# A change to a kernel

A Trainium2 kernel in raw Bass. Each change is traced through the code before it is run; then its result is given, and at the end why.

## The inputs

From the reference program:

~~~python
D_MODEL = 1024
BATCH = 1
SEQ = 512
DEPTH = 2
EPS = 1e-6
NEG_INF = -1e30
FORCED_SCORE = 1e9
NSA_HEADS = 8
NSA_KV_GROUPS = 2
NSA_HEAD_DIM = 64
CMP_BLOCK = 32
CMP_STRIDE = 16
CMP_HIDDEN = 256
SEL_BLOCK = 64
SEL_TOP_N = 16
WINDOW = 512
NSA_Q_BLOCK = 64
MLA_HEADS = 8
MLA_Q_RANK = 256
MLA_KV_RANK = 128
MLA_NOPE_DIM = 64
MLA_ROPE_DIM = 32
MLA_V_DIM = 64
ROPE_THETA = 10000.0
ATTN_Q_BLOCK = 128
REL_BUCKETS = 32
REL_MAX_DIST = 128
CONV_WIDTH = 3
D_FF = 2816
N_EXPERTS = 8
TOP_K = 2
D_FF_EXPERT = 1408
MOE_ROW_BLOCK = 256
NSA_Q_W = NSA_HEADS * NSA_HEAD_DIM
NSA_KV_W = NSA_KV_GROUPS * NSA_HEAD_DIM
NSA_GATE_W = NSA_HEADS * 3
EVEN_IN_SIZES = (NSA_Q_W,) + (NSA_KV_W,) * 6 + (NSA_GATE_W, MLA_Q_RANK, MLA_KV_RANK, MLA_ROPE_DIM)
EVEN_IN_W = sum(EVEN_IN_SIZES)
MIX_OUT_W = NSA_HEADS * NSA_HEAD_DIM + MLA_HEADS * MLA_V_DIM
CHUNK = 64
SSM_WIDTH = D_MODEL // 4
SSM_GROUP = 16
SSM_GROUPS = SSM_WIDTH // SSM_GROUP
SSM_STATE = 64
GMLP_WIDTH = D_MODEL // 4
def setup_inputs(seed=0):
    out = dict(first_inputs(seed))
    for name, value in second_inputs(seed + 1).items():
        if name != "x":
            out[name + "_2"] = value
    return out
def setup_inputs(seed=0):
    import zlib
    import numpy as np
    out = dict(_drawn_inputs(seed))
    spreads = {}
    factors = {'nsa_q_norm': 7.212,
     'nsa_k_norm': 3.805,
     'nsa_cmp_pos': 2.939,
     'mla_cq_norm': 3.705,
     'mla_ckv_norm': 3.895,
     'mla_q_norm': 4.744,
     'mla_k_norm': 5.407,
     'moe_b_router': 3.222,
     'attn_norm_g_2': 3.213,
     'ssm_a_re_2': 64.0,
     'ssm_a_im_2': 38.568,
     'ssm_log_dt_2': 40.048,
     'ssm_b_re_2': 53.88,
     'ssm_b_im_2': 53.64,
     'ssm_c_re_2': 54.096,
     'ssm_c_im_2': 54.704,
     'ssm_b_glu_2': 64.0,
     'gmlp_v_g_2': 8.0,
     'gmlp_b_s_2': 7.371,
     'q_norm_g_2': 8.0,
     'k_norm_g_2': 8.0,
     'lambda_k2_2': 3.829,
     'subln_g_2': 40.933,
     'ffn_norm_g_2': 4.272,
     'conv_b_2': 4.24}
    for name, (base, spread) in spreads.items():
        noise = np.random.default_rng([zlib.crc32(name.encode()), seed]).standard_normal(out[name].shape)
        drawn = base * np.exp(spread * noise) if base else spread * noise
        out[name] = jnp.asarray(drawn.astype(out[name].dtype))
    for name, factor in factors.items():
        out[name] = (out[name] * factor).astype(out[name].dtype)
    return out
~~~

## The kernel

This version passes the check below. Parts that the changes do not touch are left out, as marked.

~~~python
import math
from contextlib import ExitStack
import numpy as np
import concourse.bass as bass
from concourse import mybir
F32 = mybir.dt.float32
F32R = mybir.dt.float32r
I32 = mybir.dt.int32
U32 = mybir.dt.uint32
ALU = mybir.AluOpType
AXIS = mybir.AxisListType
ACT = mybir.ActivationFunctionType
P = 128
T = 512
# ... lines 15 to 36 left out
RUN = P // 32
RUNS = T // RUN
# ... lines 39 to 44 left out
HELD_SLOTS = 2
UNITS_LATE = 4 * NT
SLOTS = 5
# ... lines 48 to 67 left out
        at, w = CONST[name]
# ... lines 69 to 120 left out
def build(nc, A, out, upto=99):
    ctx = ExitStack()
    with ctx:
# ... lines 124 to 130 left out
        ring = sb("ring", SLOTS * SLOT)
        turns = ExitStack()
        turns.close()
        hid_r = turns.enter_context(nc.sbuf_tensor("hid_parts", [P, 2 * KE * T], F32R))
# ... lines 135 to 145 left out
        arena = sb("arena", 26880)
# ... lines 147 to 162 left out
        def region(base, *dims):
            n = int(np.prod(dims))
            ap = arena[:, base:base + n]
            if len(dims) == 2:
                return ap.rearrange("p (a b) -> p a b", a=dims[0])
            return ap
# ... lines 169 to 202 left out
        pT_buf = region(SCR + 6 * T, 2, T)
        rp = region(18688, 2, T)
        rq = region(18688 + 2 * T, 2, T)
        rp2 = region(SCR + 5 * T, 3, T)
        rq2 = region(18688 + 4096 - 2 * T, 2, T)
        hid = region(0, KF, T)
        sg = region(SCR, 2, T)
        acc = region(SCR, 4, T)
        gg = region(SCR + 4 * T, 2, T)
        cs = region(SCR, 2, T)
        cu = region(SCR + 2 * T, 2, T)
        cacc = region(SCR + 4 * T, 2, T)
        hid_hi = hid_r[:, 0:KE * T].rearrange("p (k t) -> p k t", k=KE)
        hid_lo = hid_r[:, KE * T:2 * KE * T].rearrange("p (k t) -> p k t", k=KE)
        mix_hi, mix_lo = hid_hi, hid_lo
        unit_buf = unit_r[:, :].rearrange("p (u a n) -> p u a n", u=UNITS, a=2)
        unscaled = region(21504, 2, T)
        rows_in = region(0, 4, D)
        rows_out = region(4 * D, 2, D)
        sgE = region(6 * D, 2, CAP)
        zero_rows = region(21504, D)
        got = region(15360, 8, D)
        y_hi, y_lo = (y_r[:, 2 * D * a:2 * D * (a + 1)].rearrange("p (b d) -> p b d", b=2) for a in range(2))
        slotT = slot_r.rearrange("p (b t) -> p b t", b=2)
        xg = region(6 * D + 640, KD, CAP)
        hidE = region(6 * D + 1920, KE, CAP)
        yT = region(6 * D + 3680, KD, CAP)
        xn4 = region(11264, NT, D)
        onehot = {0: region(6 * D + 3680, NT, CAP), NE - 1: region(11264, NT, CAP)}
        u_runs = region(0, 8, RUNS)
        ugv = region(1024, NT, T)
        qD = region(3072, 4, T)
# ... lines 235 to 240 stand in the diff
        dead = CONST["cosm"][0]
        s5_tabs = [[cst[:, dead:dead + T], region(11264, T), region(11776, T)],
                   [region(14336, T), region(14848, T), region(26368, T)]]
        s5_in = [region(at, 4, 3 * P) for at in (9216, 22784)]
        s5_out = [region(at, 4, 4 * P) for at in (12288, 24320)]
        z_re, z_im, z_sum = (xnT[:, i, :] for i in range(3))
        turned = [xnT[:, 3 + i, :] for i in range(3)]
        out_parts = [xnT[:, 6, :], xnT[:, 7, :], krT[:, :]]
        s5_wide = region(15360, 2, D)
        s5_turned = region(17408, 8, 3 * P)
        s5_b = region(20480, 2, 256)
        s5_c = region(20992, 2, 256)
        c_runs = region(21504, 2, 8 * 160).rearrange("p m (j n) -> p m j n", j=8)
        b_last = [region(24064 + T * l, 2, 256).rearrange("p m (j n) -> p m j n", j=8) for l in range(L2)]
        b_tmp = region(25088, 4, P)
        c_tmp = region(15360, 4, 256)
        c_dif = region(16384, 8, P)
        intra = cst[:, CONST["cosm"][0]:CONST["cosm"][0] + 8 * P].rearrange("p (j n) -> p j n", j=8)
        tab_cos, tab_sin, tab_dif, tab_neg, tab_sum = (region(15360 + D * m, 8, RUNS) for m in range(5))
        tab_tmp = region(20480, 2, 512)
        wn = krT[:, :].rearrange("p (a b) -> p a b", a=4)
        wT = wT_buf[:, :].rearrange("p (a b) -> p a b", a=4)
        vn = held[:, 0:2, :].rearrange("p a (b n) -> p (a b) n", b=2)
        dead = CONST["bandm"][0]
        vgain = cst[:, dead:dead + 256]
        lamrow = cst[:, dead + 256:dead + 512].rearrange("p (a b) -> p a b", a=4)
        dead = CONST["cosm"][0] + 6 * P
        subg = cst[:, dead:dead + P]
        lamjunk = cst[:, dead + P:dead + 2 * P]
        sgl = region(11264, 2, T)
        _s = [0]
        def small_cols(n, of=small):
# ... lines 273 to 312 left out
        def S(name):
            if name not in made:
                made[name] = ctx.enter_context(nc.semaphore(name))
            return made[name]
        bank_filled = [S(f"bank_filled{i}") for i in range(BANKS)]
        bank_drained = [S(f"bank_drained{i}") for i in range(BANKS)]
        slot_landed = [S(f"slot_landed{i}") for i in range(SLOTS)]
        over_filled = [S(f"over_filled{i}") for i in range(BANKS)]
        over_drained = [S(f"over_drained{i}") for i in range(BANKS)]
        over_landed = [S(f"over_landed{i}") for i in range(SLOTS)]
        number = {}
        tiles = {False: 0, True: 0}
        chunks, over_chunks = [], []
        landed, landed_over = [0] * SLOTS, [0] * SLOTS
# ... lines 327 to 337 left out
        def wait_drained(eng, key):
            eng.wait_ge(drained_sem(key), number[key] // BANKS + 1)
        rows = []
        col = {}
        def add_rows(name, n, parts):
            col[name] = sum(r[0] for r in rows)
            rows.append((n, parts))
# ... lines 345 to 393 left out
        for h in range(8):
            groups1.append(group(f"mq{h}", 1, QK, T, "mean96", [vcol("mla_q_norm")], [None], "m", qm[0:QK, h, :]))
        for h in range(8):
            groups1.append(group(f"mk{h}", 1, QK, T, "mean96", [vcol("mla_k_norm")], [None], "m", km[0:QK, h, :]))
        def groups2(l):
            g = []
            for h in range(4):
                g.append(group(f"dq{h}", 1, P, T, "mean64", [vcol("q_norm_g_2", l)], [None], "d", qD[:, h, :]))
                g.append(group(f"dk{h}", 1, P, T, "mean64", [vcol("k_norm_g_2", l)], [None], "d", kD[:, h, :]))
# ... lines 403 to 405 left out
        def nsa_units(g):
            made_units = []
            for h in range(4 * g, 4 * g + 4):
                for b, kind in enumerate(("cmp", "sel", "win")):
                    made_units.append(dict(
# ... lines 411 to 413 left out
                            [kc_stack[:, g, a, :] for a in range(2)] if kind == "cmp" else
                            [k_stack[:, a, 0 if kind == "sel" else 1, 0:n] for a in range(2)]),
                        v=lambda kt, w, kind=kind: (vc[0:w, :] if kind == "cmp" else
                                                    vsw[0:w, kt, (0 if kind == "sel" else P):][:, 0:P]),
                        dst=lambda t, h=h: otok[:, t, h * 64:h * 64 + 64]))
            return made_units
        mla_units = []
        for h in range(8):
            mla_units.append(dict(
                kind="mla", h=h, first=True, vw=P, at=64 * (h % 2), w=64,
                q=lambda t, h=h: qm[0:QK, h, t * P:(t + 1) * P],
                k=lambda n, h=h: [km[0:QK, h, 0:n]],
                v=lambda kt, w, h=h: vm[:, kt, P * (h // 2):P * (h // 2) + P],
                dst=lambda t, h=h: otok[:, t, 512 + h * 64:512 + h * 64 + 64]))
        units1 = nsa_units(0) + mla_units + nsa_units(1)
        steps = {"a1": (0, [(u, t) for u in units1 for t in range(NT)])}
        def bias_of(u, t):
            n = keys_of(u, t)
            if u["kind"] == "cmp":
                at = T - P + NC - P * t
                return band[:, u["h"], at:at + 16 * (n - 1) + 1:16]
            if u["kind"] in ("sel", "win"):
                return band[:, u["h"], T - n:T]
            return c("bandm")[:, T - n:T]
        NORMS = ["ev_mix", "ev_ffn", "od_mix", "od_ffn", "at0", "ff0", "at1", "ff1"]
        norm_gain = {"ev_mix": ("ev_mix_norm", 0), "ev_ffn": ("ev_ffn_norm", 0), "od_mix": ("od_mix_norm", 0),
                     "od_ffn": ("od_ffn_norm", 0), "at0": ("attn_norm_g_2", 0), "at1": ("attn_norm_g_2", 8),
                     "ff0": ("ffn_norm_g_2", 0), "ff1": ("ffn_norm_g_2", 8)}
        norm_after = {"ev_ffn": "out1", "od_mix": "ffn1", "od_ffn": "out_od", "at0": f"moe{NE - 1}",
                      "ff0": "out2_0", "at1": "ffn2_0", "ff1": "out2_1"}
        WHOLE_NORMS = ["ev_mix", "od_ffn"]
        SPLIT_NORMS = ["ev_ffn", "od_mix", "at0", "ff0", "at1", "ff1"]
        units = []
# ... lines 447 to 452 stand in the diff
                     8: "out2_1"}.get(upto, "ffn2_1")
        def xn_of(s, t):
            return xn4[:, t, :] if s == "od_ffn" else xn[:, t % 2, :]
        norm_of = {norm_after[s]: s for s in SPLIT_NORMS if s != "at0"}
        def rstd_rows(s):
            return region(10752, T) if s in ("at0", "at1") else krT[:, :]
        x_in = [S(f"x_in{t}") for t in range(NT)]
        block = ctx.enter_context(nc.Block())
        @block.tensor
        def _(pe):
            def claim(key):
                n = tiles[over(key)]
                tiles[over(key)] += 1
                assert key not in number, key
                number[key] = n
                if n >= BANKS:
                    pe.wait_ge(drained_sem(key), n // BANKS)
                return psum[n % BANKS]
            def fill(ins, key):
                ins.then_inc(filled_sem(key)[0], 1)
            slot_at, users = [0, 0], [{}, {}]
            narrow = [False]
            def take_slot(parts, o):
                n = SLOTS - HELD_SLOTS if narrow[0] and not o else SLOTS
                slot = slot_at[o] if slot_at[o] < n else 0
                slot_at[o] = slot + 1
                entry = [slot, parts, None, users[o].get(slot)]
                users[o][slot] = entry
                (over_chunks if o else chunks).append(entry)
                (landed_over if o else landed)[slot] += 16 * len(parts)
                return slot
            def chunk(*parts, over=False):
                slot = take_slot(parts, over)
# ... lines 486 to 488 left out
            def split_chunk(stage, *parts, order=(0, 1, 2, 3)):
# ... lines 490 to 492 left out
                for a in order[0:size // UNIT]:
                    mine.append(len(units))
                    units.append([stage, ring[:, slot * SLOT + a * UNIT:slot * SLOT + (a + 1) * UNIT],
                                  (slot_landed[slot], landed[slot]), None])
                chunks[-1][2] = (S("units_split"), len(units))
# ... lines 498 to 629 left out
            def release_by(key, back=1):
                (over_chunks if over(key) else chunks)[-back][2] = filled_sem(key)
# ... lines 632 to 656 left out
            def normed(groups, tag, mm, between=None):
                raw_n = []
                for i in range(len(groups) + 2):
                    if between and i == len(groups):
                        between(i, 0)
                    if i < len(groups):
                        mm(groups[i])
                        raw_n.append(sq_at[0])
# ... lines 665 to 736 left out
            def tmajor(s, kh, lhs, W, c0=0, halves=2):
                for n in range(halves):
                    ps = [claim(("dn", s, n, t)) for t in range(NT)]
                    for k0 in range(0, kh, 4):
# ... lines 741 to 749 left out
                        if k0 + kn < kh:
# ... lines 751 to 754 left out
                            (over_chunks if o else chunks)[-1][2] = (sem, used[o])
# ... lines 756 to 775 left out
            def mm1(g):
# ... lines 777 to 805 left out
                elif name == "kw":
                    ks_w = mm1.w
                    ks_chunk = len(chunks) - 1
# ... lines 809 to 822 left out
                    chunks[ks_chunk][2] = filled_sem(key)
# ... lines 824 to 832 left out
                elif name == "kc":
                    for kv in range(2):
                        ps = [claim(("ch", kv, m)) for m in range(2)]
                        pe.wait_ge(S("blocks_ready"), 4 * (kv + 1))
                        for a in range(2):
# ... lines 838 to 846 left out
                            if a == 0:
                                used[0] += 1
                                ins.then_inc(S("rows_used"), 1)
                                chunks[-1][2] = (S("rows_used"), used[0])
# ... lines 851 to 905 left out
            tmajor3("out1", "out1", KD, mix_hi, mix_lo, A["ev_w_out"][0])
# ... lines 907 to 1015 left out
            for e in range(NE):
# ... lines 1017 to 1022 left out
                for m0 in range(0, KD, PER_BANK):
                    ps = claim(("yt", e, m0))
                    for m in range(m0, min(KD, m0 + PER_BANK)):
# ... lines 1026 to 1029 left out
                        if m + 1 < min(KD, m0 + PER_BANK):
                            used[0] += 1
                            ins.then_inc(S("rows_used"), 1)
                            chunks[-1][2] = (S("rows_used"), used[0])
# ... lines 1034 to 1044 left out
            before_over.append(len(chunks))
# ... lines 1046 to 1058 left out
            for l in range(L2):
# ... lines 1060 to 1065 left out
                s5_loads.append((len(chunks), l, 0))
# ... lines 1067 to 1091 left out
                def state_out(a):
                    ps = claim(("yp", l, a))
# ... lines 1094 to 1102 left out
                    fill(ins, ("yp", l, a))
# ... lines 1104 to 1157 left out
                    elif i == 8 and end:
                        attend(6)
                wait_drained(pe, ("u", l, 1))
                wait_drained(pe, ("dn", f"vd{l}", 0, NT - 1))
                normed(groups2(l), f"g2_{l}", mm2, between)
                s5_loads.append((len(chunks), l, 1))
                state_in(0)
                attend(7)
                attend(8)
                state_in(1)
                for m in range(9, UNITS_LATE + 1):
                    attend(m)
                    if m == 9:
                        state_out(0)
                    for k in TURN_AFTER.get(m, ()):
                        turn_tile(k)
                    if m == 13:
                        state_out(1)
                def glu():
                    w = chunk((0, 2, 256, A["ssm_w_glu_2"][l]))
                    pe.wait_ge(S("yg_ready"), 2 * (l + 1))
                    for m in range(2):
                        ps = claim(("glu", l, m))
                        for k in range(2):
                            ins = pe.matmul(ps[:, :], w[:, k * 256 + m * P:k * 256 + (m + 1) * P], yg[:, k, :],
                                            start=k == 0, stop=k == 1)
                        fill(ins, ("glu", l, m))
                    release_by(("glu", l, 1))
                def after_k(k):
                    if k == 5:
                        turn_tile(7)
                    if k == 6:
                        glu()
# ... lines 1191 to 1196 stand in the diff
                        rows=((4, 5, 6, 7), (2, 3, 0, 1)), after_k=after_k)
                if upto <= 6 + 2 * l:
                    return
                ffn3(f"ff{l}", f"ffn2_{l}", A["w_up_2"][l][:, 0:FF], A["w_up_2"][l][:, FF:2 * FF], A["w_down_2"][l],
                     f"ff{l}")
                if upto <= 7 + 2 * l:
                    return
        @block.sync
        def _(sp):
            for t in range(NT):
                sp.dma_start(x[:, t, :], A["x"][0, t * P:(t + 1) * P, :]).then_inc(x_in[t], 16)
            def load(queue, n, sems):
                slot, parts, _, earlier = queue[n]
                if earlier:
                    sp.wait_ge(*earlier[2])
                for part in parts:
                    at, kn, w, src = part[:4]
                    pitch = part[4] if len(part) > 4 else w
                    base = slot * SLOT + at
                    if pitch == w:
                        dst = ring[:, base:base + kn * w].rearrange("p (k n) -> p k n", k=kn)
                    else:
                        dst = ring[:, slot * SLOT:slot * SLOT + kn * pitch].rearrange(
                            "p (k n) -> p k n", k=kn)[:, :, at:at + w]
                    sp.dma_start(dst, src.rearrange("(k p) n -> p k n", p=P)).then_inc(sems[slot], 16)
            def load_tab(l, a, m):
                sp.dma_start(s5_tabs[a][m], s5_dram[l, a, :, m * T:(m + 1) * T])\
                  .then_inc(s5_landed["half1" if a else "tabs0"], 16)
            def load_in(l, a):
                at = S5_TABS
                sp.dma_start(s5_in[a], s5_dram[l, a, :, at:at + S5_IN].rearrange("p (j n) -> p j n", j=4))\
                  .then_inc(s5_landed["half1" if a else "in0"], 16)
            def load_out(l, a):
                at = S5_TABS + S5_IN
                sp.dma_start(s5_out[a], s5_dram[l, a, :, at:at + S5_OUT].rearrange("p (j n) -> p j n", j=4))\
                  .then_inc(s5_landed["half1" if a else "out0"], 16)
            def load_s5(l, late):
                tag = f"g2_{l}"
                if not late:
                    wait_filled(sp, ("u", l, 0))
                    sp.wait_ge(S(f"mats_stored{l}"), 16 * 8)
                    sp.wait_ge(S(f"intra_stored{l}"), 16 * 2)
                    sp.wait_ge(S(f"tabs_stored{l}"), 16 * 6)
                    load_in(l, 0)
                    load_tab(l, 0, 0)
                    return
                wait_drained(sp, (tag, "dk3", "raw", 0))
                load_tab(l, 0, 1)
                load_tab(l, 0, 2)
                load_out(l, 0)
                wait_filled(sp, (tag, "dk3", "ms"))
                load_in(l, 1)
                load_tab(l, 1, 0)
                load_tab(l, 1, 1)
# ... lines 1251 to 1257 stand in the diff
                    with sp.If(n_tokens > CAP):
                        for q in range(n - SLOTS, n):
                            sp.wait_ge(*chunks[q][2])
                        for q in range(len(over_chunks)):
                            load(over_chunks, q, over_landed)
                        for t in range(NT):
                            wait_drained(sp, ("dn", f"over{NE - 1}", 1, t))
                for at, l, late in s5_loads:
                    if at == n:
                        load_s5(l, late)
                if n < len(chunks):
                    load(chunks, n, slot_landed)
                if n == 0:
                    sp.dma_start(cst[:, EARLY:], A["constants"][:, EARLY:]).then_inc(S("tables_in"), 16)
            for t in range(NT):
                wait_drained(sp, ("dn", last_down, 1, t))
                sp.dma_start(out[0, t * P:(t + 1) * P, :], x[:, t, :]).then_inc(S("out_written"), 16)
            sp.wait_ge(S("out_written"), 16 * NT)
        @block.scalar
        def _(act):
            n_link = [0]
            def link(ins):
                n_link[0] += 1
                ins.then_inc(S("act_chain"), 1)
                act.wait_ge(S("act_chain"), n_link[0])
            def drain(ins, key):
                ins.then_inc(drained_sem(key), 1)
            act.dma_start(cst[:, 0:EARLY], A["constants"][:, 0:EARLY]).then_inc(S("consts_in"), 16)
            act.wait_ge(S("rowbuf_clear"), 1)
            for dst, src in first_rows:
                act.dma_start(dst, src).then_inc(S("first_rows_in"), 16)
            def ln_exp_table():
                act.preload_act_table_set("natural_log_exp_and_others")
            def norm_stage(s):
# ... lines 1292 to 1295 left out
                def scaled(t):
                    act.activation(xn_of(s, t), x[:, t, :], ACT.Copy, scale=rstd[:, t:t + 1])\
# ... lines 1298 to 1317 left out
            def rstd_and_rows(s, last, bias):
# ... lines 1319 to 1324 left out
                drain(act.activation(rstd_rows(s), ps[:, :], ACT.Copy), ("rb", s))
# ... lines 1326 to 1349 left out
            def round_tile(dst):
                src = whole[:, rounded[0] % 2, :]
                rounded[0] += 1
                act.activation(dst, src, ACT.Copy).then_inc(S("tile_rounded"), 1)
            def round_input(s, t, half):
                name, g0 = norm_gain[s]
                ps = wait_filled(act, ("nt", s, t, half))
                for k in range(4):
                    ins = act.activation(x_hi[:, 4 * half + k, t * P:(t + 1) * P], ps[:, k * P:(k + 1) * P], ACT.Copy,
# ... lines 1359 to 1398 left out
            def attention(stage, first=-2, end=None):
                base, todo = steps[stage]
                for i in range(first, len(todo) if end is None else end):
# ... lines 1402 to 1411 left out
                    if 0 <= i + 1 < len(todo):
# ... lines 1413 to 1420 left out
                        drain(act.activation(pT_buf[0:w, j % 2, 0:kts * P], ps[0:w, 0:kts * P], ACT.Copy), ("T", j))
            def turn_mix(s, tiles, first):
                for t in range(NT):
                    for half in range((tiles + 3) // 4):
# ... lines 1425 to 1427 left out
                        act.activation(mix_hi[:, k0:k0 + n, t * P:(t + 1) * P],
                                       ps[:, 0:n * P].rearrange("p (k q) -> p k q", k=n), ACT.Copy)\
                           .then_inc(S("rows_rounded"), 1)
            norm_stage("ev_mix")
            def pre1(g):
                if g["name"] == "q1":
                    for a, w in ((0, 512), (512, REV - 512)):
                        ps = wait_filled(act, ("t5", a))
                        drain(act.activation(t5rows[0:HN, a:a + w], ps[0:HN, 0:w], ACT.Copy), ("t5", a))
# ... lines 1437 to 1445 left out
                if g["name"] == "kw":
                    for kv in range(2):
                        for gr in range(2):
# ... lines 1449 to 1451 left out
                            act.activation(z[0:64, :], ps[0:64, :], ACT.Copy)
                            drain(act.activation(z[64:128, 0:T - 1], ps[64:128, 1:T], ACT.Copy), key)
                elif g["name"] == "cq":
                    for t in range(NT):
                        ps = wait_filled(act, ("vs", t))
                        act.activation(vsw[:, t, :], ps[:, 0:256], ACT.Copy)
                        drain(act.activation(gat[:, t * 24:(t + 1) * 24], ps[:, 256:280], ACT.Sigmoid), ("vs", t))
                elif g["name"] == "kc":
                    ps = wait_filled(act, ("kr",))
                    drain(act.activation(krT[64:96, :], ps[64:96, :], ACT.Copy), ("kr",))
# ... lines 1462 to 1466 left out
                elif g["name"] == "mq0":
                    ps = wait_filled(act, ("vcr",))
                    drain(act.activation(vc[0:NC, :], ps[0:NC, 0:P], ACT.Copy), ("vcr",))
            normed(groups1, "g1", pre1)
            for t in range(NT):
                ps = wait_filled(act, ("vm", t))
                drain(act.activation(vm[:, t, :], ps[:, :], ACT.Copy), ("vm", t))
# ... lines 1474 to 1480 left out
            def silu_pairs(s, n_pairs, buf=sg, width=T, between=None, at=0):
                for j in range(n_pairs):
# ... lines 1483 to 1487 left out
                    pair_keys.append(("up", s, j, 1))
# ... lines 1489 to 1525 left out
            def gather(e):
                for k0 in range(0, KD, PER_BANK):
                    ps = wait_filled(act, ("xg", e, k0))
                    for k in range(k0, min(KD, k0 + PER_BANK)):
                        ins = act.activation(xg[:, k, :], ps[:, (k - k0) * CAP:(k - k0 + 1) * CAP], ACT.Copy,
# ... lines 1531 to 1543 left out
            def turn_y(e, half):
                cols = slice(half * 512, (half + 1) * 512)
                if e == NE - 1:
                    for b, w in ((0, P), (1, TAIL)):
# ... lines 1548 to 1550 left out
                        act.activation(y_hi[0:w, b, cols], ps[0:w, :], ACT.Copy).then_inc(S("y_rounded"), 1)
# ... lines 1552 to 1554 left out
                for b, w in ((0, P), (1, TAIL)):
                    key = ("yb", e, half, b)
                    ps = wait_filled(act, key)
                    drain(act.activation(rows_out[0:w, b, cols], ps[0:w, :], ACT.Copy), key)
# ... lines 1559 to 1563 left out
            def turn_s5(q):
                if q == 2:
                    act.wait_ge(S("mats_stored0"), 16 * 8)
                for i in range(4):
                    key = ("s5x", q, i)
                    ps = wait_filled(act, key)
                    if q % 2:
                        for k in range(4):
                            ins = act.activation(c_runs[:, i // 2, 4 * (i % 2) + k, 0:32],
                                                 ps[:, k * 160:k * 160 + 32], ACT.Copy)
                    else:
                        ins = act.activation(s5_turned[:, 4 * (i % 2):4 * (i % 2) + 4, (i // 2) * P:(i // 2 + 1) * P],
                                             ps[:, :].rearrange("p (a b) -> p a b", a=4), ACT.Copy)
                    drain(ins, key)
            def place_intra(l):
# ... lines 1579 to 1581 left out
                for a in range(2):
                    ps = wait_filled(act, ("s5g", l, a))
                    for s in range(RUN):
                        rows = slice(32 * s, 32 * s + 32)
                        ins = act.activation(intra[rows, 4 * a:4 * a + 4, 32 * s:P],
                                             ps[rows, :].rearrange("p (j n) -> p j n", j=4)[:, :, 0:P - 32 * s], ACT.Copy)
                    drain(ins, ("s5g", l, a))
            gather(0)
            for e in range(NE):
# ... lines 1591 to 1593 left out
                for m0 in range(0, KD, PER_BANK):
                    n = min(KD, m0 + PER_BANK) - m0
                    ps = wait_filled(act, ("yt", e, m0))
                    drain(act.activation(yT[:, m0:m0 + n, :], ps[:, 0:n * CAP].rearrange("p (k n) -> p k n", k=n),
                                         ACT.Copy), ("yt", e, m0))
# ... lines 1599 to 1603 left out
                elif e == S5_ROUNDS:
                    for b, w in ((0, P), (1, TAIL)):
# ... lines 1606 to 1608 left out
                        drain(act.activation(slotT[0:w, b, :], ps[0:w, :], ACT.Copy), ("oh", b))
# ... lines 1610 to 1622 left out
            for l in range(L2):
                (norm_added if l else norm_results)(f"at{l}")
                act.wait_ge(S("rstd_ready"), SPLIT_NORMS.index(f"at{l}") + 1)
                def take_rows(s, dst):
                    for t in range(NT):
                        key = ("dn", s, 0, t)
                        ps = wait_filled(act, key)
                        drain(act.activation(dst[:, t, :], ps[:, :], ACT.Copy, scale=rstd[:, t:t + 1]), key)
# ... lines 1631 to 1639 left out
                drain(act.activation(wT, ps[:, :].rearrange("p (a b) -> p a b", a=4), ACT.Copy), ("wt", l))
# ... lines 1641 to 1650 left out
                def scale_map(m):
                    n = P * (m % NT + 1)
                    s_, at = 2 * (m % 3) + 1, 2 * (m % 4) + 1
                    act.wait_ge(S("ratio_ready"), UNITS_LATE * l + m + 1)
                    act.activation(late_p[:, s_, 0:n], late_p[:, s_, 0:n], ACT.Copy, scale=coef[:, at:at + 1])\
                       .then_inc(S("map_scaled"), 1)
                def copy_turned(m):
                    n = P * (m % NT + 1)
                    if m >= 2:
                        wait_filled(act, ("O2", l, m - 2))
                    ps = wait_filled(act, ("T2", l, m))
                    drain(act.activation(late_pT[:, m % 2, 0:n], ps[:, 0:n], ACT.Copy), ("T2", l, m))
                def take_values(m):
                    h, t = divmod(m, NT)
                    at = 2 * (m % 4)
                    ps = wait_filled(act, ("O2", l, m))
                    if m:
                        wait_drained(act, ("O2", l, m - 1))
                    act.activation(qD[:, h, t * P:(t + 1) * P], ps[:, 0:P], ACT.Copy, scale=coef[:, at:at + 1])
                    drain(act.activation(lamjunk, ps[:, 0:P], ACT.Square, scale=coef[:, at:at + 1],
                                         accum_out=sub_s[:, m:m + 1]), ("O2", l, m))
                    if t == NT - 1:
                        wait_drained(act, ("O2", l, m))
                        cols = slice(4 * h, 4 * h + 4)
                        link(act.activation(sub_l[:, cols], sub_s[:, cols], ACT.Ln, scale=1.0 / P, bias=c("eps")))
                        act.activation(sub_r[:, cols], sub_l[:, cols], ACT.Exp, scale=-0.5).then_inc(S("sub_rms"), 1)
                def attend(i):
                    if i + 2 < UNITS_LATE:
                        probs(i + 2)
                    if 0 <= i + 1 < UNITS_LATE:
                        scale_map(i + 1)
                    if 0 <= i < UNITS_LATE:
                        copy_turned(i)
                    if i >= 1:
                        take_values(i - 1)
# ... lines 1686 to 1696 stand in the diff
                    ps = wait_filled(act, ("mt", l, k))
                    act.activation(mix_hi[:, k, :], ps[:, :], ACT.Copy).then_inc(S("rows_rounded"), 1)
                def between(i, end):
                    if 4 <= i < 8:
                        attend(2 * i - 10 + end)
                    elif i == 8 and end:
                        attend(6)
                normed(groups2(l), f"g2_{l}", lambda g: None, between)
                attend(7)
# ... lines 1706 to 1717 stand in the diff
                    ps = wait_filled(act, ("glu", l, m))
                    drain(act.activation(sgl[:, m, :], ps[:, :], ACT.Sigmoid, bias=vcol("ssm_b_glu_2", 2 * l + m)),
# ... lines 1720 to 1726 stand in the diff
                for half in range(2):
                    a0, a1 = KE * half, KE * (half + 1)
                    for j in range(a0, a1 + 1):
                        if j < a1:
                            n = KF * l + j
                            for a in range(2):
                                wait_drained(act, ("up", f"ffn2_{l}", j, a))
                                if n >= 2:
                                    act.wait_ge(S("gated"), n - 1)
                                f = 22 * a + j
                                act.activation(acc[:, 2 * a + n % 2, :], unscaled[:, a, :], ACT.Identity,
                                               scale=vcol("conv_w_2", 132 * l + 88 + f),
                                               bias=vcol("conv_b_2", 44 * l + f)).then_inc(S("tap2_done"), 1)
                            act.wait_ge(S("taps_done"), 2 * n + 1)
                            act.activation(gg[:, n % 2, :], acc[:, n % 2, :], ACT.Gelu_apprx_tanh)\
                               .then_inc(S("gelu_done"), 1)
                        if j > a0:
                            act.wait_ge(S("gated"), KF * l + j)
                            round_tile(hid_hi[:, (j - 1) % KE, :])
                if upto <= 7 + 2 * l:
                    return
        @block.gpsimd
        def _(pool):
            pool.memset(rowbuf, 0.0).then_inc(S("rowbuf_clear"), 1)
            pool.wait_ge(S("rowbuf_clear"), 1)
            pool.memset(relb[32:33, :], 1.0).then_inc(S("rowbuf_clear"), 1)
            for dst, src in later_rows:
                pool.dma_start(dst, src).then_inc(S("rows_in"), 16)
            pool.dma_start(relb[0:32, :], A["rel_bias"]).then_inc(S("rel_in"), 16)
            pool.dma_start(t5hot[0:33, :], A["t5_table"]).then_inc(S("rel_in"), 16)
            rope_n = [0]
            split_n = [0]
            def split(stage, most=None):
                while split_n[0] < len(units) and units[split_n[0]][0] == stage and most != 0:
# ... lines 1761 to 1770 left out
                    pool.tensor_tensor(lo, raw, hi.bitcast(F32), ALU.subtract).then_inc(S("units_split"), 1)
# ... lines 1772 to 1792 left out
            def part_heads(src, at, w):
# ... lines 1794 to 1800 left out
                pool.tensor_tensor(lo, src, hi.bitcast(F32), ALU.subtract).then_inc(S("heads_split"), 1)
# ... lines 1802 to 1891 left out
            def times_pole(l, re, im, to_re, to_im, tmp, n):
# ... lines 1893 to 1898 left out
                pool.tensor_tensor(to_re, a, b, ALU.subtract)
# ... lines 1900 to 1905 left out
            def input_runs(l):
# ... lines 1907 to 1912 left out
                tt(xre, xre, tb, ALU.subtract)
# ... lines 1914 to 1918 left out
                for s in reversed(range(RUN)):
                    if s < RUN - 1:
# ... lines 1921 to 1925 left out
            def output_runs(l):
                for d in range(RUN):
# ... lines 1928 to 1931 left out
                for m in range(2):
                    link(pool.tensor_copy(s5_turned[:, :, m * P:(m + 1) * P].rearrange("p j (s n) -> p j s n", s=RUN),
                                          b_last[l][:, m, :, :].unsqueeze(2).broadcast_to([P, 8, RUN, 32])))
                pool.tensor_tensor(c_dif, c_runs[:, 0, :, 32:160], c_runs[:, 1, :, 32:160], ALU.subtract)\
# ... lines 1936 to 1980 left out
            for k in range(8):
# ... lines 1982 to 1984 left out
                tt(level("wr", k + 1), vr, vi, ALU.subtract)
                tt(vr, wr, wi, ALU.mult)
                link(pool.tensor_scalar(level("wi", k + 1), vr, 2.0, None, ALU.mult))
            for l in range(L2):
# ... lines 1989 to 1992 left out
                for k in range(RUNS.bit_length() - 1):
                    n = 1 << k
                    by = k + RUN.bit_length() - 1
# ... lines 1996 to 2002 left out
                    pool.tensor_tensor(tab_cos[:, :, n:2 * n], tab_cos[:, :, n:2 * n], ta, ALU.subtract)
                    tt(tab_sin[:, :, n:2 * n], tab_sin[:, :, n:2 * n], tb, ALU.add)
                tt(tab_dif, tab_cos, tab_sin, ALU.subtract)
                tt(tab_neg, tab_dif, tab_cos, ALU.subtract)
                tt(tab_sum, tab_neg, tab_cos, ALU.subtract)
# ... lines 2008 to 2027 left out
            for l in range(L2):
# ... lines 2029 to 2046 left out
                def turn_state(a):
                    wait_drained(pool, ("bu", l, a, 0))
                    pool.tensor_tensor(turned[1], turned[0], turned[1], ALU.subtract).then_inc(S("bu_turned"), 1)
# ... lines 2050 to 2083 left out
        def _(dve):
# ... lines 2085 to 2089 left out
            def drain(ins, key):
                ins.then_inc(drained_sem(key), 1)
# ... lines 2092 to 2098 left out
            def next_whole(hi, lo):
                n = made_n[0]
                made_n[0] += 1
                waiting.append((n, hi, lo))
                return whole[:, n % 2, :]
            def rests(keep):
                while len(waiting) > keep:
# ... lines 2106 to 2108 left out
                    dve.tensor_tensor(lo, src, hi.bitcast(F32), ALU.subtract).then_inc(S("tile_split"), 1)
                    dve.wait_ge(S("tile_split"), n + 1)
            rows_n = [0]
            def gain(s, t, half):
# ... lines 2113 to 2115 left out
                if s in SPLIT_NORMS:
                    rows_n[0] += 1
                    dve.wait_ge(S("rows_rounded"), rows_n[0])
                    for k in range(4):
                        where = (slice(None), 4 * half + k, slice(t * P, (t + 1) * P))
                        ins = dve.scalar_tensor_tensor(out=x_lo[where], in0=ps[:, k * P:(k + 1) * P],
                                                       scalar=vcol(name, g0 + 4 * half + k),
                                                       in1=x_hi[where].bitcast(F32), op0=ALU.mult, op1=ALU.subtract)
# ... lines 2124 to 2254 left out
            def turn_mix(s, tiles, first):
                for t in range(NT):
                    for half in range((tiles + 3) // 4):
# ... lines 2258 to 2263 left out
                        drain(dve.tensor_tensor(mix_lo[where], ps[:, 0:n * P].rearrange("p (k q) -> p k q", k=n),
                                                mix_hi[where].bitcast(F32), ALU.subtract), key)
# ... lines 2266 to 2322 left out
            def s5_angles():
# ... lines 2324 to 2326 left out
                for arg, quarter in (("sarg", 0.0), ("carg", 0.25)):
                    a, k = s5(arg), s5("turns")
                    link(dve.tensor_scalar(k, s5("th"), 1 / (2 * math.pi), quarter, ALU.mult, ALU.add))
                    link(dve.tensor_scalar(k, k, ROUND, ROUND, ALU.add, ALU.subtract))
# ... lines 2331 to 2338 left out
            def s5_factors():
# ... lines 2340 to 2355 left out
                tt(fi, fi, t1, ALU.subtract)
                for s in range(RUN):
# ... lines 2358 to 2409 left out
            dve.tensor_tensor(dlt, r3(m8)[:, :, 1], r3(m8)[:, :, 0], ALU.subtract).then_inc(S("top2_ready"), 1)
# ... lines 2411 to 2470 left out
            for half in range(2):
                for b, w in ((0, P), (1, TAIL)):
# ... lines 2473 to 2478 left out
                    drain(dve.tensor_tensor(y_lo[0:w, b, cols], ps[0:w, :], y_hi[0:w, b, cols].bitcast(F32), ALU.subtract),
# ... lines 2480 to 2494 left out
            for l in range(L2):
# ... lines 2496 to 2498 left out
                for a in range(2):
                    ps = wait_filled(dve, ("u", l, a))
                    for k in range(4):
                        rows = slice(32 * k, 32 * k + 32)
                        for s in range(RUN):
                            ins = dve.tensor_tensor(u_runs[32 * s:32 * s + 32, 4 * a + k, :], ps[rows, s:T:RUN],
                                                    rb[rows, s:T:RUN], ALU.mult)
# ... lines 2506 to 2513 left out
                tt(lam[:, 4:5], lam[:, 2:3], lam[:, 3:4], ALU.subtract)
# ... lines 2515 to 2529 left out
                def scan(a):
# ... lines 2531 to 2534 left out
                    for part, z in ((1, z_re), (2, z_im)):
                        dve.wait_ge(S("bu_turned"), 2 * n + part)
                        for k in range(4):
                            j = 8 * l + 4 * a + k
                            cols = slice(k * RUNS, (k + 1) * RUNS)
                            rb = s5("carg")[:, j:j + 1].broadcast_to([P, RUNS])
                            ins = dve.tensor_tensor_scan(z[:, cols], rb, turned[part][:, cols], 0.0, ALU.mult, ALU.add)
                    ins.then_inc(S("scan_done"), 1)
                def turn_out(a):
                    n = 2 * l + a
                    dve.wait_ge(S("scan_done"), n + 1)
                    if a:
                        wait_filled(dve, ("yp", l, a - 1))
# ... lines 2548 to 2576 left out
                def rest_late(k):
# ... lines 2578 to 2580 left out
                    drain(dve.tensor_tensor(late_lo[k], ps[:, :], mix_hi[:, k, :].bitcast(F32), ALU.subtract),
# ... lines 2582 to 2595 left out
                        attend(6)
                def spatial_gate():
                    for t in range(NT):
                        ps = wait_filled(dve, ("sgu", l, t))
                        for h in range(4):
                            hs = slice(h * 64, (h + 1) * 64)
                            ins = dve.scalar_tensor_tensor(out=ugv[:, t, hs], in0=ps[:, hs],
                                                           scalar=vcol("gmlp_b_s_2", 4 * l + h), in1=ugv[:, t, hs],
                                                           op0=ALU.add, op1=ALU.mult)
                        drain(ins, ("sgu", l, t))
                dve.wait_ge(S("v_rms"), l + 1)
                for t in range(NT):
                    dve.scalar_tensor_tensor(out=vn[:, t, :], in0=ugv[:, t, 256:512], scalar=s5("rstd")[:, t:t + 1],
                                             in1=vgain, op0=ALU.mult, op1=ALU.mult).then_inc(S("vn_ready"), 1)
                normed2(l, rb, between)
                turn_in(0)
                attend(7)
                scan(0)
                attend(8)
                turn_out(0)
                turn_in(1)
                attend(9)
                scan(1)
                for m in range(10, UNITS_LATE + 1):
                    attend(m)
                    if m == 11:
                        turn_out(1)
                    for k in TURN_AFTER.get(m - 1, ()):
                        rest_late(k)
                subln(3)
                rest_late(7)
                for m in range(2):
                    wait_drained(dve, ("glu", l, 1))
# ... lines 2629 to 2635 stand in the diff
                    return
                rb = wait_rows(f"ff{l}")
                for j in range(KF):
                    n = up2[0]
                    up2[0] += 1
                    for a in range(2):
                        key = ("up", f"ffn2_{l}", j, a)
                        ps = wait_filled(dve, key)
                        b = unscaled[:, a, :]
                        drain(dve.tensor_tensor(b, ps[:, :], rb, ALU.mult), key)
                        dve.wait_ge(S("tap2_done"), 2 * n + a + 1)
                        o = acc[:, 2 * a + n % 2, :]
                        f = 22 * a + j
                        link(dve.scalar_tensor_tensor(out=o[:, 1:T], in0=b[:, 0:T - 1],
                                                      scalar=vcol("conv_w_2", 132 * l + 44 + f), in1=o[:, 1:T],
                                                      op0=ALU.mult, op1=ALU.add))
                        dve.scalar_tensor_tensor(out=o[:, 2:T], in0=b[:, 0:T - 2],
                                                 scalar=vcol("conv_w_2", 132 * l + f), in1=o[:, 2:T],
                                                 op0=ALU.mult, op1=ALU.add).then_inc(S("taps_done"), 1)
                    dve.wait_ge(S("taps_done"), 2 * n + 2)
                    dve.wait_ge(S("gelu_done"), n + 1)
                    dve.tensor_tensor(next_whole(hid_hi[:, j % KE, :], hid_lo[:, j % KE, :]), gg[:, n % 2, :],
                                      acc[:, 2 + n % 2, :], ALU.mult).then_inc(S("gated"), 1)
                    rests(1)
                    if j % KE == KE - 1:
                        rests(0)
                        add_down(f"ffn2_{l}" + "_half" * (j < KE))
                if upto <= 7 + 2 * l:
                    return
_INS = [
    "x", "rel_bias", "ev_mix_norm", "ev_w_in", "nsa_q_norm", "nsa_k_norm", "nsa_cmp_pos", "nsa_cmp_w1", "nsa_cmp_w2",
    "mla_cq_norm", "mla_ckv_norm", "mla_w_uq", "mla_w_ukv", "mla_q_norm", "mla_k_norm", "ev_w_out", "ev_ffn_norm",
    "ffn_w_gate", "ffn_w_up", "ffn_w_down", "od_mix_norm", "od_w_in", "conv_w", "od_w_out", "od_ffn_norm",
# ... lines 2669 to 2688 left out
~~~

## The check

Each version is built for the chip and then run in the instruction-level simulator with its race detector on. The run must end, and the outputs must be finite and agree with the reference within bounds. A version can fail by a data race, a semaphore race, a deadlock, NaN or inf, wrong values, a read of memory that it has not written, or a refusal by the build. The simulator fills memory that was never written with NaN and refuses most reads of bytes that still belong to an earlier tile. The race detector takes semaphore waits and drains, with what follows from them, as order. Queue order serves between TensorE's matmuls and transposes, except in the row-tile case below; on another engine it does not order a compute instruction's write after an earlier compute instruction's read, whatever the distance. It also counts as data races, when nothing orders them, two engines on one PSUM bank and 32-partition quadrant, reads included; two matmuls from different row tiles of one tiling mode into one bank and quadrant; and two Pool instructions in which different Q7 cores both read or both write the same 16 partitions, the cores being counted from each operand's start partition. A wait on an engine's compute instruction covers its earlier compute instructions. Most reads of SBUF or PSUM bytes last written under another tensor's name are refused, padding included.

## Change 1, to the kernel above

~~~diff
--- before.py
+++ after.py
@@ -235,6 +235,8 @@
         kD = region(5120, 4, T)
         vD = region(7168, NT, T)
         yg = region(21760, 2, T)
+        y_in_order = yg.rearrange("p m (s r) -> p m r s", s=RUN)
+        y_runs = region(9216, 2, T)
         held = ring[:, (SLOTS - HELD_SLOTS) * SLOT:SLOTS * SLOT].rearrange("p (a t) -> p a t", a=8)
         late_p, late_pT = held[:, 0:6, :], held[:, 6:8, :]
         late_lo = [hid_r[:, at:at + T] for at in (10240, 10752, 9216, 9728, 5120, 5632, 6144, 6656)]
@@ -447,6 +449,7 @@
         unit_of = {}
         before_over = []
         s5_loads = []
+        y_moves = []
         s5_landed = {name: S(f"s5_{name}") for name in ("in0", "tabs0", "out0", "half1")}
         half1_all = 16 * 5
         last_down = {2: "out1", 3: "ffn1", 4: "out_od", 5: f"moe{NE - 1}", 6: "out2_0", 7: "ffn2_0",
@@ -1191,6 +1194,7 @@
                 narrow[0] = False
                 if slot_at[0] >= SLOTS - HELD_SLOTS:
                     slot_at[0] = 0
+                y_moves.append((len(chunks) + SLOTS - HELD_SLOTS, l))
                 for slot in range(SLOTS - HELD_SLOTS, SLOTS):
                     users[0][slot] = [slot, (), filled_sem(("O2", l, UNITS_LATE - 1)), None]
                 tmajor3(f"out2_{l}", f"out2_{l}", KD, lambda k: mix_hi[:, k, :], lambda k: late_lo[k], A["w_out_2"][l],
@@ -1251,7 +1255,17 @@
                 sp.wait_ge(S("rope_done"), 16 + 8 * (l + 1))
                 load_tab(l, 1, 2)
                 load_out(l, 1)
+            def move_runs(l, a):
+                wait_drained(sp, ("yp", l, a))
+                for k in range(4):
+                    for s in range(RUN):
+                        sp.dma_start(yg[32 * k:32 * k + 32, a, s * RUNS:(s + 1) * RUNS],
+                                     y_runs[32 * s:32 * s + 32, a, k * RUNS:(k + 1) * RUNS]).then_inc(S(f"y_moved{a}"), 16)
             for n in range(len(chunks) + 1):
+                for at, l in y_moves:
+                    if at == n:
+                        for a in range(2):
+                            move_runs(l, a)
                 if n in before_over:
                     sp.wait_ge(S("most_ready"), 1)
                     n_tokens = sp.value_load(most_i[0:1, 0:1], min_val=0, max_val=T)
@@ -1686,11 +1700,7 @@
                 def take_runs(a):
                     key = ("yp", l, a)
                     ps = wait_filled(act, key)
-                    for k in range(4):
-                        for s in range(RUN):
-                            ins = act.activation(yg[32 * k:32 * k + 32, a, s:T:RUN],
-                                                 ps[32 * s:32 * s + 32, k * P:(k + 1) * P], ACT.Copy)
-                    drain(ins, key)
+                    drain(act.activation(y_runs[:, a, :], ps[:, :], ACT.Copy), key)
                 def round_late(k):
                     if k == 2:
                         wait_filled(act, ("mt", l, 3))
@@ -1706,12 +1716,12 @@
                 wait_drained(act, ("sgu", l, NT - 1))
                 for m in range(8, UNITS_LATE + 1):
                     attend(m)
-                    if m in (10, 14):
-                        take_runs(m // 4 - 2)
+                    if m in (9, 13):
+                        take_runs((m - 9) // 4)
                     for k in TURN_AFTER.get(m, ()):
                         round_late(k)
                 for a in range(2):
-                    wait_drained(act, ("yp", l, a))
+                    act.wait_ge(S(f"y_moved{a}"), 16 * 16 * (l + 1))
                     act.activation(yg[:, a, :], yg[:, a, :], ACT.Gelu_apprx_tanh).then_inc(S("yg_ready"), 1)
                 round_late(7)
                 for m in range(2):
@@ -1720,7 +1730,8 @@
                           ("glu", l, m))
                 for m in range(2):
                     act.wait_ge(S("y_gated"), 2 * l + m + 1)
-                    act.activation(mix_hi[:, m, :], yg[:, m, :], ACT.Copy).then_inc(S("y_parted"), 1)
+                    act.activation(mix_hi[:, m, :].rearrange("p (r s) -> p r s", s=RUN), y_in_order[:, m],
+                                   ACT.Copy).then_inc(S("y_parted"), 1)
                 if upto <= 6 + 2 * l:
                     return
                 norm_added(f"ff{l}")
@@ -2629,7 +2640,8 @@
                     dve.tensor_tensor(yg[:, m, :], yg[:, m, :], sgl[:, m, :], ALU.mult).then_inc(S("y_gated"), 1)
                 for m in range(2):
                     dve.wait_ge(S("y_parted"), 2 * l + m + 1)
-                    dve.tensor_tensor(late_lo[m], yg[:, m, :], mix_hi[:, m, :].bitcast(F32), ALU.subtract)\
+                    dve.tensor_tensor(late_lo[m].rearrange("p (r s) -> p r s", s=RUN), y_in_order[:, m],
+                                      mix_hi[:, m, :].bitcast(F32).rearrange("p (r s) -> p r s", s=RUN), ALU.subtract)\
                        .then_inc(S("y_split"), 1)
                 add_down(f"out2_{l}")
                 if upto <= 6 + 2 * l:
~~~

### Trace

**Step 1. Hunks.**
- `y_in_order` is a permuted view of `yg`. `y_runs = region(9216, 2, T)` is a new name on arena 9216 to 10240.
- `y_moves` is a new list, filled during the PE trace.
- `y_moves.append((len(chunks) + SLOTS - HELD_SLOTS, l))` sits just before `tmajor3` of `out2_l`.
- `move_runs` on sync issues 16 DMAs per `a`, `y_runs` to `yg`, on `y_moved0` or `y_moved1`.
- `take_runs` becomes one ScalarE copy of a whole bank to `y_runs`, and it drains the `yp` key.
- `take_runs` moves from m = 10, 14 to m = 9, 13. The Gelu waits for `y_moved{a}`.
- `mix_hi` rows 0 and 1, and `late_lo[0]` and `late_lo[1]`, are made through `y_in_order`.

**Step 2. Do the values still reach the right tokens?**
RUN is 4 and RUNS is 128. The old code put `ps[32s+i, 128k+r]` at `yg[32k+i, a, 4r+s]`. The new code stores `y_runs[32s+i, a, 128k+r]`, and the DMA puts it at `yg[32k+i, a, 128s+r]`.
- k=0, s=0, r=0: column 0, token 0.
- k=2, s=1, r=5: partitions 64 to 95, column 133, token 21.
- k=3, s=3, r=127: column 511, token 511.

`"p m (s r) -> p m r s"` reads column 128s+r at position (r, s). The destination `"p (r s) -> p r s"` has (r, s) at 4r+s, so token order returns.
Between the two, Gelu is elementwise. The GLU matmul mixes partitions and leaves columns alone, its bias is per partition, and `sgl` multiplies `yg` in the same column order. The layout agrees throughout.

**Step 3. Operand shapes.**
`y_in_order[:, m]` is [128, 128, 4] with element steps 1 and 128, and partitions come only from dim 0. Both destinations are [128, 128, 4], contiguous. The second VectorE input is the bitcast `mix_hi` in the same shape; all start at partition 0. Each DMA moves 32 partitions of 128 contiguous fp32, 512 bytes, SBUF to SBUF, in one dtype. The ScalarE copy reads one 512-column PSUM bank. All are legal.

**Step 4. What occupies 9216 to 10240?**
`vD` is 7168 to 9216 and ends exactly there. `s5_in[0]` is 9216 to 10752, so `y_runs` overlays it. `rstd_rows` begins at 10752.
Can the copy overwrite matrices still in use? PE issues `state_in(0)`, then `attend(7)`, `attend(8)`, `state_in(1)`, `attend(9)`, `state_out(0)`. `take_runs(0)` begins with `ps = wait_filled(act, key)` on `("yp", l, 0)`, and a wait on PE's instruction covers its earlier ones. The bodies of `state_in` are left out, but `s5_in[1]` is a separate buffer at 22784 and `s5_out[0]` is at 12288. Matmul reads of `s5_in[0]` in `state_in(0)` precede the write.
The DMA that filled `s5_in[0]` precedes those reads.

For l=1, `load_in(1, 0)` writes these bytes again. Sync first does `wait_filled(sp, ("u", l, 0))`. That matmul follows the layer 0 `glu`, which waited for `yg_ready`, which ScalarE raised after `y_moved0` and `y_moved1`. The layer 0 DMA reads have ended. The layer 1 ScalarE write follows ScalarE's own layer 0 waits.

**Step 5. Who else used the `yg` bytes, 21760 to 22784?**
`rq2` begins at 18688 + 4096 - 1024 = 21760, exactly the same range, and `unscaled` is 21504 to 22528. The writer is now sync's DMA. The late part of `load_s5` runs at an earlier chunk number and contains `sp.wait_ge(S("rope_done"), 16 + 8 * (l + 1))`, so sync has seen the rotations end.
For `unscaled` in `ffn2_0`, sync waits for a `yp` drain by ScalarE, which comes after ScalarE's own reads and its waits on that layer's taps and gates. Layer 0's last VectorE read of `yg` precedes `y_split`, which the `out2_0` output depends on. Nothing is left unordered here.

**Step 6. Is `y_runs` written before the DMAs read it, and are the DMAs finished before Gelu?**
`wait_drained(sp, ("yp", l, a))` is met by the copy itself, now the draining instruction. The copy covers all 128 partitions and 512 columns.
Each `a` has 4 × 4 = 16 DMAs at 16 each: 256 per layer. ScalarE waits for `16 * 16 * (l + 1)`, 256 then 512. The Trainium skill's DMA page warns that a partial total on a shared semaphore proves nothing, but each wait here asks for every increment issued so far. Layer 1's increments cannot begin before layer 0's wait has passed. The 16 destinations are disjoint.

**Step 7. Can sync reach the move?**
Let L be `len(chunks)` at the append. From `held`, 2 × SLOT = 8 × 512, so SLOT is 2048. `w_out_2` needs 8 × 1024 = 8192 columns, four chunks, plus the glu chunk: L to L+4. The value L+3 therefore exists, and the loop also visits `len(chunks)`.
Before the move, L, L+1 and L+2 are loaded. If `slot_at` is 0 they use slots 0, 1, 2; if 1, slots 1, 2, 3; if 2, slots 2, 3, 4. The three are always distinct, so none waits for another in the window. Slots 3 and 4 wait for `("O2", l, 15)`, filled by PE in its attention loop, which does not need the move. Slots 0 to 2 wait on releases of chunks taken before L.
The late `load_s5` is at n = L, before the move, and its waits concern `groups2`.

Could the move close a loop with out2? PE runs k=4, 5, `turn_tile(7)`, k=6, then `glu`, which waits for Gelu. ScalarE waits for `y_moved`, then does Gelu, then `round_late(7)`. Sync's move waits only for `yp` drains at m = 9 and 13. No load before it needs `glu` or tile 7. The glu chunk, at L+1, is loaded before the move is issued, and the move needs nothing from it. No cycle appears.

**Step 8. Does moving `take_runs` one unit earlier block ScalarE?**
PE issues `state_out(0)` after `attend(9)`, and ScalarE does `take_runs(0)` after its own `attend(9)`. VectorE does `turn_out(0)` after `attend(8)` and `turn_in(1)` before its `attend(9)`, so neither seems to need ScalarE's unit 10 work.
At m = 13, PE runs `attend(13)`, any `turn_tile(k)`, then `state_out(1)`. ScalarE does `take_runs(1)` before any m = 13 `round_late` call. VectorE's `turn_out(1)` is at m = 11 and waits for `scan_done`, `yp` 0 and `z_sum_ready`. A bank claimed by `state_out(1)` waits for the tile eight claims back, not the `mt` tile just made. The bodies of PE's `attend` and `turn_tile`, and `TURN_AFTER`, are left out; the printed lines show no need for later ScalarE work.

**Step 9. Removed waits.**
`wait_drained(act, ("yp", l, a))` guarded Gelu against ScalarE's own copy. Its replacement follows that copy through sync and the DMAs. VectorE touches `yg` only after `("glu", l, 1)` is drained, later than Gelu. ScalarE's `mix_hi` copy waits for `y_gated`, and VectorE's subtraction waits for `y_parted`. These remain.

**Step 10. Weighing.**
No fault was found. The riskiest new access is the `y_runs` overlay on `s5_in[0]`, closed by the `yp` fill wait in `take_runs` and, for the next layer, by `wait_filled(sp, ("u", l, 0))`. Next is the move's place in sync's queue, closed by three distinct slots before L+3. What doubt remains lies in unprinted users of arena 9216 and in the unprinted PE turning order. The forecast is a pass.

Verdict before the run: it passes the check (chance of passing: 84 in 100).

### Result

The version failed with a data race.

~~~text
RaceCondition: Single-core race (core 0)
WRITE(hid_parts) without proper synchronization with prior op READ(arena) that updates y_moved0 to 16, but this WRITE only waited on y_moved0 >= 0. The prior op is SDMA packets on HWDGE queue of SP (qSPDynamicHW) engines 0,1,2,3,4,5,6,7,8,9,10,11,12,13,14,15 (#391 on engine 0).
Prior Instruction I-18770 :  SP DMACopy wait:S[bank_drained0]>=126 out=[dt.float32@arena_set+21760:[[26880, 32], [1, 128]]] in=[dt.float32@arena_set+9216:[[26880, 32], [1, 128]]] queue=qSPDynamicHW mode=Copy oob_is_err=True cce_op=AluOpType.bypass single_packet=False ant_dge_precooked=False  update:S[y_moved0]+=16
Current Instruction I-29539 : DVE TensorTensor wait:S[rows_rounded]>=33 out=[dt.float32r@hid_parts_set+9216:[[11264, 128], [1, 512]]] in=[dt.float32@bank1_set:[[512, 128], [1, 512]], dt.float32@hid_parts_set+1024:[[11264, 128], [1, 512]]] op=AluOpType.subtract  update:S[bank_drained1]++1
~~~

## Trying a fix

The message sets a VectorE write of `hid_parts` at 9216 against a sync DMA read of `arena` at 9216, queued on `y_moved0`. The write is `rest_late(2)`: `late_lo[2]` is `hid_r[:, 9216:9728]`, and it waits for `rows_rounded`, never for `y_moved0`. A conflict of a write with a read between two names in SBUF means shared bytes; likely both tensors start at one address, since `hid_parts` spans 11264 columns, just as `hid` does. The changed line `y_runs = region(9216, 2, T)` therefore lies on `late_lo[2]` and `late_lo[3]`, both written without regard to the move. A repair can supply 1024 columns dead from m = 9 until the move ends. Columns 10240 to 11264 qualify: they are `late_lo[0]` and `late_lo[1]`, written only after `y_parted`. A wait in `rest_late` would leave ScalarE's copy racing those tiles.

~~~diff
--- before.py
+++ after.py
@@ -237,5 +237,5 @@
         yg = region(21760, 2, T)
         y_in_order = yg.rearrange("p m (s r) -> p m r s", s=RUN)
-        y_runs = region(9216, 2, T)
+        y_runs = region(10240, 2, T)
         held = ring[:, (SLOTS - HELD_SLOTS) * SLOT:SLOTS * SLOT].rearrange("p (a t) -> p a t", a=8)
         late_p, late_pT = held[:, 0:6, :], held[:, 6:8, :]
~~~

The first half lies on `s5_in[0]`, read before `state_out(0)`. The second lies on the `at` norm's `rstd_rows`, whose printed VectorE reads end with `normed2`, before the scans that likely feed `state_out(1)`. The writes of `late_lo[0]` and `late_lo[1]` follow both moves through Gelu, glu, `y_gated` and `y_parted`. No space or count grows. The risks are an unprinted late reader of `rstd_rows` and a second fault on `yg` that the first hid; a pass is likely. Chance of passing: 85 in 100.

The patched version passed the check.

The run confirms that 10240 to 11264 is free for the copy and the move; no chip ran it. The patch cures the fault and gives up nothing of the change. The common start address and the feed of `state_out(1)` were guesses at left-out lines. "A wait in `rest_late` would leave ScalarE's copy racing" is false: `y_moved` follows the copy's drain, so a wait for it comes after both; but a wait for `y_moved1` in `rest_late(3)` would be a deadlock, since VectorE raises the `out_parts_ready` that `state_out(1)` needs only later, in `turn_out(1)`.

## Why change 1 failed

The rule comes from the message: a write under one tensor's name must be ordered after an earlier read of the same bytes under another's. Before the change `take_runs` wrote `yg` straight from PSUM, so no staging buffer lay under the late tiles.

A chip is exposed too: the Trainium skill's page "DMA: Bandwidth & Descriptors" says that the engines of a DMA finish independently and that only the full semaphore count proves completion. `rest_late` waited for none of it, so a late DMA could copy low-part values into `yg`.

The trace in hindsight. Step 4 went wrong. It asked "What occupies 9216 to 10240?" and answered only with `arena` names: "`s5_in[0]` is 9216 to 10752, so `y_runs` overlays it". It assumed that `hid_r` was separate memory.

The print pointed the other way. `hid_r` sits in its own `turns` stack, `2 * KE * T` and `hid = region(0, KF, T)` both come to 11264 columns, and `late_lo` skips the columns of `qD` (3072 to 5120) and `vD` (7168 to 9216) while reusing `kD`'s 5120 to 7168. The list that names 9216 and 9728 stands in the diff's own context.

Step 9 looked only at accesses of `yg`, and never at the `late_lo[2]` and `late_lo[3]` writes of `rest_late`. Step 10 named the `s5_in[0]` overlay as the riskiest access and called it closed; its closing lines order S5 users, not `rest_late`. It placed part of the remaining doubt in "unprinted users of arena 9216", although a user was printed. Steps 2, 3 and 6 hold; the patched version keeps the layout, the operand shapes and the DMA counts that they checked.

To carry over. When a change puts a new buffer into reused SBUF, list the occupants under every tensor name that may overlay those columns, not just the views of the same tensor. Then check that the new buffer's first write is ordered after their earlier uses, and that each later write of theirs is ordered after the new reader's completion, here the moving DMA's.
